# A change to a kernel

A Trainium2 kernel in raw Bass. Each change is traced through the code before it is run; then its result is given, and at the end why.

## The inputs

From the reference program:

~~~python
D_MODEL = 1024
BATCH = 1
SEQ = 512
DEPTH = 1
DEC_BATCH = 1
DEC_SEQ = 256
PAST_LEN = 128
DIL_PAIRS = ((128, 1), (512, 4), (2048, 16))
N_DIL_GROUPS = 3
A_HEADS_PER_GROUP = 4
A_HEADS = N_DIL_GROUPS * A_HEADS_PER_GROUP
A_HEAD_DIM = 64
A_QKV = A_HEADS * A_HEAD_DIM
A_OUT = A_HEADS_PER_GROUP * A_HEAD_DIM
Q_BLOCK = 128
NEG_INF = -1e30
N_REL_BUCKETS = 32
REL_MAX_DISTANCE = 1024
GLA_HEADS = 4
GLA_K_WIDTH = D_MODEL // 2
GLA_V_WIDTH = D_MODEL
GLA_DK = GLA_K_WIDTH // GLA_HEADS
GLA_DV = GLA_V_WIDTH // GLA_HEADS
GATE_RANK = 16
GATE_TAU = 16.0
GLA_CHUNK = 64
N_GROUPS = 4
EXPERTS_PER_GROUP = 8
N_EXPERTS = N_GROUPS * EXPERTS_PER_GROUP
EXPERT_FF = 256
TOP_K_INNER = 2
EPS = 1e-6
SPLITS = (A_QKV, A_QKV, A_QKV, GLA_K_WIDTH, GLA_K_WIDTH, GLA_V_WIDTH, GLA_V_WIDTH, GATE_RANK, GATE_RANK, D_MODEL, D_MODEL)
IN_WIDTH = sum(SPLITS)
kernel_name = 'hybrid_dilated_gla_hmoe_encoder'
_drawn_inputs = setup_inputs
def setup_inputs(seed: int = 0) -> dict:
    key = jax.random.key(seed)
    ks = jax.random.split(key, 24)
    nrm = lambda k, shape, s: jax.random.normal(k, shape, jnp.float32) * s
    L = DEPTH
    return {
        'x_prompt': nrm(ks[0], (BATCH, SEQ, D_MODEL), 1.0),
        'x_sample': nrm(ks[1], (DEC_BATCH, DEC_SEQ, D_MODEL), 1.0),
        'norm_mix': 1.0 + nrm(ks[2], (L, D_MODEL), 0.02),
        'w_in': nrm(ks[3], (L, D_MODEL, IN_WIDTH), D_MODEL ** -0.5),
        'rel_bias': nrm(ks[4], (N_REL_BUCKETS, A_HEADS), 0.5),
        'w_gate_f': nrm(ks[5], (L, GATE_RANK, GLA_K_WIDTH), GATE_RANK ** -0.5),
        'b_gate_f': nrm(ks[6], (L, GLA_K_WIDTH), 0.1),
        'w_gate_b': nrm(ks[7], (L, GATE_RANK, GLA_K_WIDTH), GATE_RANK ** -0.5),
        'b_gate_b': nrm(ks[8], (L, GLA_K_WIDTH), 0.1),
        'gla_norm': 1.0 + nrm(ks[9], (L, GLA_DV), 0.02),
        'w_proj_a': nrm(ks[10], (L, A_OUT, D_MODEL), A_OUT ** -0.5),
        'w_proj_b': nrm(ks[11], (L, GLA_V_WIDTH, D_MODEL), GLA_V_WIDTH ** -0.5),
        'w_out': nrm(ks[12], (L, D_MODEL, D_MODEL), D_MODEL ** -0.5),
        'norm_moe': 1.0 + nrm(ks[13], (L, D_MODEL), 0.02),
        'w_router_group': nrm(ks[14], (L, D_MODEL, N_GROUPS), D_MODEL ** -0.5),
        'b_router_group': nrm(ks[15], (L, N_GROUPS), 0.01),
        'w_router_expert': nrm(ks[16], (L, D_MODEL, N_EXPERTS), D_MODEL ** -0.5),
        'b_router_expert': nrm(ks[17], (L, N_EXPERTS), 0.01),
        'w_exp_gate': nrm(ks[18], (L, N_EXPERTS, D_MODEL, EXPERT_FF), D_MODEL ** -0.5),
        'w_exp_up': nrm(ks[19], (L, N_EXPERTS, D_MODEL, EXPERT_FF), D_MODEL ** -0.5),
        'w_exp_down': nrm(ks[20], (L, N_EXPERTS, EXPERT_FF, D_MODEL), EXPERT_FF ** -0.5),
        'norm_final': 1.0 + nrm(ks[21], (D_MODEL,), 0.02),
    }
def setup_inputs(seed=0):
    import zlib
    import numpy as np
    out = dict(_drawn_inputs(seed))
    spreads = {}
    factors = {'gla_norm': 3.179,
     'b_router_group': 53.866,
     'b_router_expert': 10.261,
     'norm_final': 7.541}
    for name, (base, spread) in spreads.items():
        noise = np.random.default_rng([zlib.crc32(name.encode()), seed]).standard_normal(out[name].shape)
        drawn = base * np.exp(spread * noise) if base else spread * noise
        out[name] = __import__('jax').numpy.asarray(drawn.astype(out[name].dtype))
    for name, factor in factors.items():
        out[name] = (out[name] * factor).astype(out[name].dtype)
    return out
~~~

## The kernel

This version passes the check below. Parts that the changes do not touch are left out, as marked.

~~~python
from contextlib import ExitStack
import concourse.bass as bass
from concourse import mybir
F32, F32R, I32, U32 = mybir.dt.float32, mybir.dt.float32r, mybir.dt.int32, mybir.dt.uint32
ALU = mybir.AluOpType
ACT = mybir.ActivationFunctionType
AX = mybir.AxisListType
P = 128
D = 1024
KD = D // P
S_PROMPT, S_SAMPLE = 512, 256
T = S_PROMPT + S_SAMPLE
NT = T // P
HALF = T // 2
# ... lines 15 to 17 left out
HD = 64
AW = AH * HD
GH = 4
DK, DV = 128, 256
CH = 64
NCH = T // CH
RANK = 16
# ... lines 25 to 30 stand in the diff
NEG = -1e30
EPS = 1e-6
NBK = 32
VEC = 3 * P
NV = 1 + 2 * (NG - 1)
# ... lines 36 to 42 left out
GW = 256
class Jobs:
# ... lines 45 to 47 left out
    def new(self, engine):
        self.by.append(engine)
        self.count[engine] += 1
        self.evac.append(self.count[engine])
        return len(self.by) - 1
class Step:
    def __init__(self, kind=None, a=None, b=None, d=None, dest=None, first=None, g=None, h=None, half=None,
                 heads=None, i=None, k=None, ktiles=None, lo=None, n=None, nc=None, q=None, s=None, t=None,
                 u=None, width=None):
        self.kind, self.a, self.b, self.d, self.dest, self.first, self.g = kind, a, b, d, dest, first, g
        self.h, self.half, self.heads, self.i, self.k, self.ktiles, self.lo = h, half, heads, i, k, ktiles, lo
        self.n, self.nc, self.q, self.s, self.t, self.u, self.width = n, nc, q, s, t, u, width
        self.job = self.sc = self.pt = self.pv = self.hi = self.prev = self.seq = None
        self.which = {"kind": kind, "a": a, "d": d, "dest": dest, "first": first, "h": h, "i": i, "s": s}
def interleave(a, b):
    out, j = [], 0
    for i, s in enumerate(a):
        out.append(s)
        while j < len(b) and (j + 1) * len(a) <= (i + 1) * len(b) + len(b) - 1 and j * len(a) < (i + 1) * len(b):
            out.append(b[j])
            j += 1
    return out + b[j:]
def plan():
    steps = []
    S = Step
    def groups():
# ... lines 74 to 76 left out
        g += [("gate", 0)]
        for h in range(GH):
            g += [("qkb", h), ("vb", h)]
        g += [("og", h) for h in range(GH)]
        for m in range(4):
            g += [("ma", m), ("mb", m), ("pa", m), ("pb", m)]
# ... lines 83 to 85 left out
    gnum = {g: n for n, g in enumerate(glist)}
    def proj(name, idx):
        n = gnum[name, idx]
        r = []
        if name in ("q", "k"):
            r = [S(kind="ws", g=n, b=b, s=s, dest=(name, idx)) for b in range(2) for s in range(2)]
        elif name == "gate":
            r = [S(kind="ws", g=n, b=0, s=s, dest=(name, idx)) for s in range(2)]
        elif name in ("qkb", "ma", "pa", "mb", "pb"):
            r = [S(kind="ws", g=n, b=b, s=s, dest=(name, idx)) for b in range(2) for s in range(2)]
        elif name in ("v", "vb", "og", "out"):
            r = [S(kind="ts", g=n, i=i, dest=(name, idx)) for i in range(NT)]
        if n + 2 < len(glist):
            r.append(S(kind="w", g=n + 2))
        return r
    for i in range(NT + 2):
        if i < NT:
            if i < NV:
                steps.append(S(kind="vec", a=i))
            steps.append(S(kind="norm", i=i))
        if i == NT:
            steps.append(S(kind="w", g=0))
        if i >= 2:
            steps += [S(kind="hT", i=i - 2, half=h) for h in range(2)]
    steps.append(S(kind="w", g=1))
    steps += proj("q", 0) + proj("k", 0) + proj("v", 0)
    def units(a):
        u = []
        for first, n in SEQS:
            for t in range(n):
                i = first + t
                if a == 0:
                    lo, hi = (P // 2 if t == 0 else 0), (3 * P // 2 if t == n - 1 else 2 * P)
                    ktiles = [x for x in (i - 1, i, i + 1) if first <= x < first + n]
                    u += [S(a=a, i=i, heads=[h], lo=lo, width=hi - lo, ktiles=ktiles, first=first) for h in range(AH)]
                else:
                    u += [S(a=a, i=i, heads=[h, h + 2], lo=0, width=P, ktiles=[i], first=i) for h in range(2)]
# ... lines 123 to 125 left out
    for n, u in enumerate(flat):
        u.n = n
    for a in range(NG):
        r = []
        us = allu[a]
        for k in range(len(us) + 2):
            if k < len(us):
                r.append(S(kind="sc", u=us[k]))
            if 1 <= k <= len(us):
                r.append(S(kind="pt", u=us[k - 1]))
            if k >= 2:
                r.append(S(kind="pv", u=us[k - 2]))
                if a and (k == len(us) + 1 or us[k - 1].i != us[k - 2].i):
                    r.append(S(kind="natural", a=a, i=us[k - 2].i))
        if a + 1 < NG:
            other = proj("q", a + 1) + proj("k", a + 1) + proj("v", a + 1)
        else:
            other = proj("gate", 0) + proj("qkb", 0)
        steps += interleave(r, other)
    v = proj("vb", 0)
    z = [S(kind="z", h=0, d=d, s=s) for d in range(2) for s in range(2)]
    other = v[3:] + z
    steps += v[0:3] + [S(kind="comb")]
    for i in range(NT + 2):
        if i < NT:
            steps.append(S(kind="mix", i=i))
# ... lines 152 to 160 stand in the diff
            nc_ = 2 * n
            r += [S(kind="state", h=h, first=first, nc=nc_, t=t, d=d) for t in range(nc_ - 1) for d in range(2)]
            for t in range(n + 1):
                if t < n:
                    r.append(S(kind="intra", h=h, i=first + t, first=first, n=n))
# ... lines 166 to 184 stand in the diff
    steps += [S(kind="mixT", k=k) for k in range(KD - 2, KD)]
    for m in range(3):
        steps += proj("out", m)
    r = proj("out", 3)
    for i in range(NT + 2):
        if i >= 2:
            steps += [S(kind="h2T", i=i - 2, half=h) for h in range(2)]
        if i < NT:
            steps += [r[i], S(kind="norm2", i=i)]
        if i >= 2:
            steps.append(S(kind="router", i=i - 2))
    steps += [S(kind="route"), S(kind="rank"), S(kind="place"), S(kind="table")]
    jobs = Jobs()
    act_evacuates = {"q", "k", "v", "gate", "qkb", "vb", "og", "ma", "mb"}
    last_of_group = {}
    for s in steps:
        if s.kind in ("ws", "ts"):
            s.job = jobs.new("act" if s.dest[0] in act_evacuates else "dve")
            last_of_group[s.g] = s.job
        elif s.kind in ("vec", "pv", "z", "kot", "h2T"):
            s.job = jobs.new("act")
        elif s.kind in ("hT", "sc", "oaT", "state", "intra", "o", "obT", "router", "rank", "table"):
# ... lines 207 to 216 left out
    for s in steps:
        if s.kind in ("hT", "oaT", "obT"):
            n += 1
            s.hi = n
    prev = {}
    for s in steps:
        if s.kind == "state":
# ... lines 224 to 229 stand in the diff
    return steps, glist, gnum, flat, jobs, last_of_group
def build(nc, A, outs):
    steps, glist, gnum, units, jobs, last_of_group = plan()
    NU = len(units)
    full = steps
    find = lambda **kw: [s for s in full if all(s.which[k] == v for k, v in kw.items())]
    last_hT = find(kind="hT")[-1].job
    last_pb = last_of_group[gnum["pb", 3]]
    last_out = last_of_group[gnum["out", 3]]
    ctx = ExitStack()
    with ctx:
        BASE = 16512
        KB = 1024
        def at(name, shape, dtype, kb):
            off = BASE + int(kb * KB)
            size = 4
            for x in shape[1:]:
                size *= x
            assert off + size <= 229344, (name, off + size)
            return nc.alloc_sbuf_tensor_at(name, shape, dtype, offset=off)
# ... lines 250 to 262 left out
        gate_bias = const("gate_bias", [P, 2, GH])
# ... lines 264 to 272 left out
        gss = const("gss", [P, NT, GH])
        gstd = const("gstd", [P, NT, GH])
        grstd = const("grstd", [P, NT, GH])
        junk_gla = const("junk_gla", [P, DV])
# ... lines 277 to 292 left out
        o_att = at("o_att", [P, NT, NG, ROW], F32, 172)
        pad = at("pad", [P, 2, 3 * P], F32, 110)
        sc = at("sc", [P, 3, 512], F32, 193)
        ptr = at("ptr", [P, 3, 512], F32, 199)
        oaT_hi = at("oaT_hi", [P, 2, T], F32R, 104)
# ... lines 298 to 304 stand in the diff
        gT = at("gT", [2 * RANK, T], F32, 166)
        et = at("et", [P, 2, T], F32, 169)
        q_in = at("q_in", [P, 2, T], F32, 175)
        k_in = at("k_in", [P, 2, T], F32, 181)
        kot = at("kot", [P, 12, P], F32, 187)
# ... lines 310 to 316 stand in the diff
        mixf = at("mixf", [P, KD, T], F32, 116)
        mT_hi = at("mT_hi", [P, KD, T], F32R, 8)
        mT_lo = at("mT_lo", [P, KD, T], F32R, 32)
        x1 = at("x1", [P, NT, D], F32, 140)
        junk2 = at("junk2", [P, D], F32, 164)
# ... lines 322 to 327 left out
        def route(name, shape, dtype=F32):
# ... lines 329 to 359 left out
        before = route("before", [P, NT + 1, NE])
# ... lines 361 to 378 left out
        kinds = ("gate", "up", "down")
        m_raw, m_hi, m_lo = {}, {}, {}
        for n, x in enumerate(kinds):
# ... lines 382 to 414 left out
        act_evac, dve_evac = sem("act_evac"), sem("dve_evac")
# ... lines 416 to 421 left out
        softplus, cum, e1, qin, e2, kin, e3, ko = (sem(x) for x in ("softplus", "cum", "e1", "qin", "e2", "kin", "e3", "ko"))
        dd = sem("dd")
        gla_sq, gvar, gstd_done, ob_done = sem("gla_sq"), sem("gvar"), sem("gstd_done"), sem("ob_done")
# ... lines 425 to 472 left out
        def need(who, eng, s, value):
            if seen.get((eng, s.name), 0) < value:
                seen[eng, s.name] = value
                who.wait_ge(s, value)
        counts = {"act": 0, "dve": 0, "pool": 0}
        chains = {"act": act_chain, "dve": dve_chain, "pool": pool_chain}
        def evac_done(who, eng, job):
            by = jobs.by[job]
            need(who, eng, act_evac if by == "act" else dve_evac, jobs.evac[job])
        def evac_sem(job):
            return act_evac if jobs.by[job] == "act" else dve_evac
        MAX, SUM = slice(AW, AW + AH), slice(AW + AH, ROW)
        def by_class(dst, src, half):
            parts = []
            for first, n in SEQS:
                lo, hi = max(first * P, half * HALF), min((first + n) * P, (half + 1) * HALF)
                if lo < hi:
                    u0, cnt = (lo - first * P) // n, (hi - lo) // n
                    d = dst[:, first * P:(first + n) * P].rearrange("p (r u) -> p r u", r=n)
                    parts.append((d[:, :, u0:u0 + cnt],
                                  src[:, lo - half * HALF:hi - half * HALF].rearrange("p (u r) -> p r u", r=n)))
# ... lines 494 to 501 left out
        def group_parts(g):
            name, a = glist[g]
            w_in = A["w_in"][0]
            cols = {"q": C_QA, "k": C_KA, "v": C_VA, "vb": C_VB, "og": C_OG, "ma": C_MA, "mb": C_MB}
            if name in cols:
                return [(w_in[:, cols[name] + GW * a:cols[name] + GW * (a + 1)], KD, 0, GW)]
            if name == "gate":
                return [(w_in[:, C_GATE:C_GATE + 2 * RANK], KD, 0, 2 * RANK)]
            if name == "qkb":
                return [(w_in[:, C_QB + DK * a:C_QB + DK * (a + 1)], KD, 0, DK),
                        (w_in[:, C_KB + DK * a:C_KB + DK * (a + 1)], KD, DK, DK)]
            src = {"pa": A["w_proj_a"], "pb": A["w_proj_b"], "out": A["w_out"]}[name][0]
            return [(src[:, GW * a:GW * (a + 1)], 2 if name == "pa" else KD, 0, GW)]
# ... lines 515 to 528 left out
        def _(sp):
# ... lines 530 to 551 left out
            for s in steps:
                if s.kind == "w":
                    for g in (0, 1) if s.g == 0 else (s.g + 1,) if s.g + 1 < len(glist) else ():
                        if g >= 2:
                            need(sp, E_, wlo_done, g - 1)
                        for src, kb, c0, n in group_parts(g):
                            sp.dma_start(raw[:, g % 2, 0:kb, c0:c0 + n],
                                         src.rearrange("(k p) n -> p k n", p=P)).then_inc(raw_in[g % 2], 16)
# ... lines 560 to 593 left out
            src = {"gate": A["w_exp_gate"][0].rearrange("e (k p) n -> p e k n", p=P),
# ... lines 595 to 631 left out
        def _(pool):
# ... lines 633 to 650 left out
            link(pool.memset(mask_f[0:CH, CH:P], 0))
            link(pool.memset(mask_b[CH:P, 0:CH], 0))
            link(pool.memset(scan_mask[:, :], 1.0))
            link(pool.memset(scan_mask[:, :].rearrange("p (c t) -> p c t", t=CH)[:, :, 0:1], 0.0))
# ... lines 655 to 657 left out
            for s in steps:
                if s.kind == "w":
                    gs[0] = s.g + 1
                    g = s.g
                    if g == 2:
# ... lines 663 to 665 left out
                        link(pool.memset(pad[:, :, 0:CH], 0.0))
                        pool.memset(pad[:, :, 3 * P - CH:3 * P], 0.0).then_inc(pad_zero, 1)
# ... lines 668 to 677 left out
                elif s.kind == "comb" or (s.kind == "z" and s.h and s.d == 0 and s.s == 0):
                    h = s.h or 0
                    if h == 0:
# ... lines 681 to 683 left out
                        link(pool.memset(ptg[:, :, :], 0.0))
                    else:
                        need(pool, E_, mm, find(kind="z", h=h - 1)[-1].job + 1)
                    pool.dma_start(wgate[0:RANK, 0, :], A["w_gate_f"][0][:, h * DK:(h + 1) * DK]).then_inc(wg_in, 16)
                    pool.dma_start(wgate[RANK:2 * RANK, 1, :], A["w_gate_b"][0][:, h * DK:(h + 1) * DK]).then_inc(wg_in, 16)
                elif s.kind == "gstat":
                    need(pool, E_, mm, find(kind="o")[-1].job + 1)
                    pool.dma_start(g_gla[:, :], bcast(A["gla_norm"], DV)).then_inc(ggla_in, 16)
                elif s.kind == "mixT" and s.k < KD - 2:
# ... lines 693 to 698 left out
                elif s.kind == "norm2" and s.i == 0:
# ... lines 700 to 714 left out
            for e, x in ((0, "gate"), (0, "up"), (0, "down"), (1, "gate")):
# ... lines 716 to 719 left out
            evac_done(pool, E_, find(kind="table")[0].job)
# ... lines 721 to 724 left out
            def lo_gate(e, p, r, copied):
                pool.wait_ge(w_hi_done["gate"], e + 1)
                pool.wait_ge(x_copied, copied)
                pool.tensor_tensor(m_lo["gate"][:, r], m_raw["gate"][:, r], m_hi["gate"][:, p].bitcast(F32),
                                   ALU.subtract).then_inc(w_lo_done["gate"], 1)
# ... lines 730 to 744 left out
            def tile(e, p, k, r, u):
                if ahead(e, 3):
                    pool.wait_ge(w_lo_done["gate"], e + 2)
# ... lines 748 to 753 left out
            def beyond_tile(e, j, k, u):
                pool.wait_ge(w_lo_done["gate"], e)
# ... lines 756 to 770 left out
        def _(act):
# ... lines 772 to 777 left out
            def hi_weights(x, e, p, ring, r, u):
# ... lines 779 to 781 left out
                act.activation(m_hi[x][:, p], m_raw[x][:, r], ACT.Copy).then_inc(w_hi_done[x], 1)
            for s in steps:
                k = s.kind
                if k == "w":
# ... lines 786 to 790 left out
                    act.activation(w_hi[:, g % 2, 0:kb, 0:n], raw[:, g % 2, 0:kb, 0:n], ACT.Copy).then_inc(whi_done, 1)
                elif k == "vec":
                    need(act, E_, mm, s.job + 1)
                    act.activation(vecs[:, s.a, :], bank(s.job)[0:AH, 0:VEC], ACT.Copy)\
                       .then_inc(act_evac, 1)
                elif k == "norm":
# ... lines 797 to 802 left out
                elif k in ("hT", "oaT", "obT"):
                    need(act, E_, mm, s.job + 1)
                    if k == "hT":
                        out, src = hT_hi[:, 4 * s.half:4 * s.half + 4, s.i * P:(s.i + 1) * P], bank(s.job)[:, :]
                    elif k == "oaT":
                        out, src = oaT_hi[:, :, s.i * P:(s.i + 1) * P], bank(s.job)[:, 0:2 * P]
                    else:
                        out, src = obT_hi[:, 2 * s.h:2 * s.h + 2, s.i * P:(s.i + 1) * P], bank(s.job)[:, 0:2 * P]
                    act.activation(out, src.rearrange("p (k t) -> p k t", t=P), ACT.Copy).then_inc(hi_done, 1)
                elif k in ("ws", "ts") and jobs.by[s.job] == "act":
                    name, a = s.dest
                    need(act, E_, mm, s.job + 1)
                    b_ = bank(s.job)
                    if k == "ws":
                        src, tok = b_[:, 0:HALF], slice(s.s * HALF, (s.s + 1) * HALF)
                        if name in ("q", "k"):
                            x = qk[:, a % 2, s.b + (2 if name == "k" else 0), :]
                            for out, part in (by_class(x, src, s.s) if a else [(x[:, tok], src)]):
                                ins = act.activation(out, part, ACT.Copy, scale=HD ** -0.5 if name == "q" else 1.0)
                            ins.then_inc(act_evac, 1)
                        elif name == "gate":
                            act.activation(gT[:, tok], b_[0:2 * RANK, 0:HALF], ACT.Copy).then_inc(act_evac, 1)
                        elif name == "qkb":
                            if a >= 2:
                                need(act, E_, ko, 2 * (a - 2) + 2)
                            act.activation(qkb[a % 2][:, s.b, tok], src, ACT.Copy).then_inc(act_evac, 1)
                        else:
                            if a:
                                need(act, E_, dve_evac, jobs.evac[last_of_group[gnum["pb", a - 1]]])
                            act.activation((sga if name == "ma" else sgb)[:, s.b, tok], src, ACT.Sigmoid)\
                               .then_inc(act_evac, 1)
                    else:
                        src = b_[:, 0:GW]
# ... lines 836 to 847 stand in the diff
                    for hh, h in enumerate(u.heads):
                        if u.a == 0:
                            if u.n >= 2:
                                need(act, E_, mm, units[u.n - 2].pt + 1)
                            out = pad[:, u.n % 2, CH + u.lo:CH + u.lo + u.width]
# ... lines 853 to 858 left out
                elif k == "pt" and jobs.by[s.job] == "act":
# ... lines 860 to 862 left out
                    act.activation(ptr[:, u.n % 3, 0:n], bank(s.job)[:, 0:n], ACT.Copy).then_inc(act_evac, 1)
                elif k == "pv":
# ... lines 865 to 867 left out
                    act.activation(o_att[:, u.i, u.a, 0:AW].rearrange("p (h d) -> p h d", d=HD)[:, hs, :],
                                   bank(s.job)[:, 0:nh * HD].rearrange("p (h d) -> p h d", d=HD), ACT.Copy)\
                       .then_inc(act_evac, 1)
                elif k == "comb":
                    need(act, E_, comb_neg, 1)
                    act.activation(nmx[:, :, :, :], o_att[:, :, :, MAX], ACT.Exp).then_inc(comb_exp, 1)
                elif k == "z":
                    need(act, E_, mm, s.job + 1)
                    if s.h:
                        need(act, E_, ko, 2 * s.h)
                    act.activation(zt[:, s.d, s.s * HALF:(s.s + 1) * HALF], bank(s.job)[:, 0:HALF], ACT.Identity,
                                   bias=gate_bias[:, s.d, s.h:s.h + 1]).then_inc(act_evac, 1)
                elif k == "decay":
                    h = s.h
                    if h:
                        need(act, E_, mm, find(kind="kot", h=h - 1)[-1].job + 1)
                    for d in range(2):
                        need(act, E_, act_evac, jobs.evac[find(kind="z", h=h, d=d, s=1)[0].job])
# ... lines 886 to 890 left out
                    for d in range(2):
                        act.activation(et[:, d, :], et[:, d, :], ACT.Ln, bias=1.0).then_inc(softplus, 1)
                    for d in range(2):
                        need(act, E_, cum, 2 * h + d + 1)
# ... lines 895 to 900 stand in the diff
                    for d in range(2):
                        need(act, E_, dd, 2 * h + d + 1)
                        act.activation(et[:, d, :], et[:, d, :], ACT.Exp, scale=1.0 / 16).then_inc(e3, 1)
                elif k == "kot":
                    need(act, E_, mm, s.job + 1)
                    act.activation(kot[:, 4 * s.q:4 * s.q + 4, :].rearrange("p a b -> p (a b)"), bank(s.job)[:, :],
                                   ACT.Copy).then_inc(act_evac, 1)
                elif k == "o":
                    need(act, E_, dve_evac, jobs.evac[s.job])
                    need(act, E_, gla_sq, s.seq)
                    act.activation(junk_gla[:, :], o_gla[:, s.i, s.h * DV:(s.h + 1) * DV], ACT.Square,
                                   accum_out=gss[:, s.i, s.h:s.h + 1]).then_inc(gla_sq, 1)
                elif k == "gstat":
                    need(act, E_, gvar, 1)
                    act.activation(gstd[:, :, :], grstd[:, :, :], ACT.Sqrt).then_inc(gstd_done, 1)
                elif k == "mixT":
                    need(act, E_, mm, last_of_group[gnum["mb", 3]] + 1)
                    need(act, E_, dve_evac, jobs.evac[last_of_group[gnum["pb", s.k // 2]]])
                    act.activation(mT_hi[:, s.k, :], mixf[:, s.k, :], ACT.Copy).then_inc(mhi_done, 1)
                elif k == "norm2":
                    i = s.i
                    need(act, E_, dve_evac, jobs.evac[find(kind="ts", dest=("out", 3), i=i)[0].job])
# ... lines 923 to 926 left out
                elif k == "h2T":
                    need(act, E_, mm, s.job + 1)
                    act.activation(h2T[:, s.i % 2, 4 * s.half:4 * s.half + 4, :],
                                   bank(s.job)[:, :].rearrange("p (k t) -> p k t", t=P), ACT.Copy).then_inc(act_evac, 1)
                elif k == "route":
                    need(act, E_, mm, last_out + 1)
                    need(act, E_, mlo_done, KD)
                    hi_weights("gate", 0, 0, 2, 0, 0)
# ... lines 935 to 942 left out
            def hi_x(e, p, ring):
# ... lines 944 to 946 left out
                for half in range(2):
                    ins = act.activation(m_xT_hi[:, p, 4 * half:4 * half + 4, :],
                                         psum[B_XT[half]][:, :].rearrange("p (k t) -> p k t", t=P), ACT.Copy)
                ins.then_inc(xt_hi, 1)
            def silu(e, p, ring):
# ... lines 952 to 954 left out
                act.activation(m_sil[:, p, :], psum[B_GU[p]][:, 0:FF], ACT.Silu).then_inc(silu_done, 1)
            def hi_a(e, p, ring):
# ... lines 957 to 959 left out
                act.activation(m_aT_hi[:, p, :, :], psum[B_AT[p]][:, 0:2 * P].rearrange("p (k t) -> p k t", t=P), ACT.Copy)\
# ... lines 961 to 963 left out
            def tile(e, p, k, r, u):
                silu(e, p, 2)
                if ahead(e, 2):
                    hi_weights("gate", e + 2, p, 2, *later(r, u, 2))
# ... lines 968 to 987 left out
        def _(pe):
            E_ = "pe"
            def claim(s):
                if s.job >= BANKS:
                    evac_done(pe, E_, s.job - BANKS)
            def product3(out, pairs, split=None):
                n = len(pairs)
                for j, (l_hi, l_lo, r_hi, r_lo) in enumerate(pairs):
                    if split is not None:
                        need(pe, E_, split, j + 1)
                    pe.matmul(out, l_hi, r_hi, start=j == 0, stop=False)
                    pe.matmul(out, l_hi, r_lo, start=False, stop=False)
                    ins = pe.matmul(out, l_lo, r_hi, start=False, stop=j == n - 1)
# ... lines 1001 to 1007 stand in the diff
                if k == "vec":
                    need(pe, E_, rel_in, 32)
                    need(pe, E_, consts, 1)
                    ins = pe.matmul(b_[0:AH, 0:VEC], relx[:, (s.a + 1) // 2 * AH:((s.a + 1) // 2 + 1) * AH], onehot[:, s.a, :],
# ... lines 1012 to 1018 left out
                elif k in ("ws", "ts"):
                    g, (name, a) = s.g, s.dest
                    kb, n = group_shape(g)
                    need(pe, E_, wlo_done, g + 1)
                    x_hi, x_lo = {"pa": (oaT_hi, oaT_lo), "pb": (obT_hi, obT_lo), "out": (mT_hi, mT_lo)}\
                        .get(name, (hT_hi, hT_lo))
                    if name == "pa":
                        evac_done(pe, E_, find(kind="oaT")[-1].job)
                    elif name == "pb":
                        evac_done(pe, E_, find(kind="obT")[-1].job)
                    elif name != "out":
                        evac_done(pe, E_, last_hT)
# ... lines 1031 to 1036 left out
                    else:
                        def tokens(x):
                            if name != "v" or s.dest[1] == 0:
# ... lines 1040 to 1045 left out
                elif k == "sc":
                    u = s.u
                    evac_done(pe, E_, last_of_group[gnum["k", u.a]])
                    k0 = P * (u.i - 1) + CH + u.lo if u.a == 0 else u.first * P
                    for hh, h in enumerate(u.heads):
                        rows = slice(HD * (h % 2), HD * (h % 2) + HD)
                        ins = pe.matmul(b_[:, hh * u.width:(hh + 1) * u.width],
                                        qk[rows, u.a % 2, h // 2, u.i * P:(u.i + 1) * P],
                                        qk[rows, u.a % 2, 2 + h // 2, k0:k0 + u.width], start=True, stop=True)
                elif k == "pt":
                    u = s.u
                    need(pe, E_, probs, u.n + 1)
                    if u.a == 0:
                        need(pe, E_, pad_zero, 1)
                        src = [pad[:, u.n % 2, (t - u.i + 1) * P:(t - u.i + 2) * P] for t in u.ktiles]
                    else:
                        src = [sc[:, u.n % 3, (hh * len(u.ktiles) + j) * P:(hh * len(u.ktiles) + j + 1) * P]
                               for hh in range(len(u.heads)) for j in range(len(u.ktiles))]
                    for j, x in enumerate(src):
                        ins = pe.transpose(b_[:, j * P:(j + 1) * P], x, ident[:, :])
                elif k == "pv":
                    u = s.u
                    evac_done(pe, E_, u.pt)
                    evac_done(pe, E_, last_of_group[gnum["v", u.a]])
                    nk = len(u.ktiles)
                    for hh, h in enumerate(u.heads):
                        for j, t in enumerate(u.ktiles):
# ... lines 1073 to 1079 left out
                elif k == "z":
                    need(pe, E_, wg_in, 32 * (s.h + 1))
                    evac_done(pe, E_, last_of_group[gnum["gate", 0]])
                    ins = pe.matmul(b_[:, 0:HALF], wgate[:, s.d, :], gT[:, s.s * HALF:(s.s + 1) * HALF],
                                    start=True, stop=True)
                elif k == "kot":
                    for j in range(4):
                        d, t = divmod(4 * s.q + j, NT)
                        need(pe, E_, ko, 2 * s.h + d + 1)
                        ins = pe.transpose(b_[:, j * P:(j + 1) * P], et[:, d, t * P:(t + 1) * P], ident[:, :])
                elif k == "state":
                    evac_done(pe, E_, find(kind="kot", h=s.h)[-1].job)
# ... lines 1092 to 1098 stand in the diff
                    tok = slice(s.i * P, (s.i + 1) * P)
                    for d in range(2):
                        ins = pe.matmul(b_[:, d * P:(d + 1) * P], k_in[:, d, tok], q_in[:, d, tok], start=True, stop=True)
                elif k == "o":
                    it = find(kind="intra", h=s.h, i=s.i)[0]
                    evac_done(pe, E_, it.job)
                    stt = find(kind="state", h=s.h, first=s.first)
                    evac_done(pe, E_, stt[-1].job)
                    nch = 2 * s.n
                    parts = []
                    for half in range(2):
                        c = 2 * (s.i - s.first) + half
                        tok = slice(s.i * P + half * CH, s.i * P + (half + 1) * CH)
                        if c > 0:
# ... lines 1113 to 1125 stand in the diff
                elif k == "h2T":
                    need(pe, E_, h2_done, s.i + 1)
                    for c in range(4):
                        ins = pe.transpose(b_[:, c * P:(c + 1) * P],
                                           h2[:, s.i, (4 * s.half + c) * P:(4 * s.half + c + 1) * P], ident[:, :])
                elif k == "router":
                    need(pe, E_, moe_in, 5 * 16)
                    evac_done(pe, E_, find(kind="h2T", i=s.i)[-1].job)
# ... lines 1134 to 1153 left out
            def gate_up(e, p, r, ring):
# ... lines 1155 to 1157 left out
                for n, x in enumerate(("gate", "up")):
# ... lines 1159 to 1182 left out
            need(pe, E_, act_evac, jobs.count["act"])
# ... lines 1184 to 1201 left out
        def _(dve):
            E_ = "dve"
            def mark(ins):
                counts["dve"] += 1
                ins.then_inc(dve_chain, 1)
            def settle():
                need(dve, E_, dve_chain, counts["dve"])
# ... lines 1209 to 1223 stand in the diff
                        continue
                    b_ = bank(s.job)
                if k == "w" and dve_splits(s.g):
                    g = s.g
# ... lines 1228 to 1233 left out
                elif k == "mixT" and s.k >= KD - 2:
# ... lines 1235 to 1238 left out
                elif k == "norm":
                    i = s.i
                    need(dve, E_, sq_done, i + 1)
                    dve.tensor_scalar(rstd[:, i:i + 1], ss[:, i:i + 1], 1.0 / D, EPS, ALU.mult, ALU.add).then_inc(var_done, 1)
# ... lines 1243 to 1245 left out
                    dve.scalar_tensor_tensor(xin[:, i, :], xin[:, i, :], rstd[:, i:i + 1], g_mix[:, :],
                                             ALU.mult, ALU.mult).then_inc(xn_done, 1)
                elif k in ("hT", "oaT", "obT"):
# ... lines 1249 to 1258 left out
                elif k in ("ws", "ts"):
                    name, a = s.dest
                    need(dve, E_, mm, s.job + 1)
                    if name == "pa":
                        tok = slice(s.s * HALF, (s.s + 1) * HALF)
                        evac_done(dve, E_, last_of_group[gnum["ma", a]])
                        dve.tensor_tensor(sga[:, s.b, tok], sga[:, s.b, tok], b_[:, 0:HALF], ALU.mult).then_inc(dve_evac, 1)
                    elif name == "pb":
                        tok = slice(s.s * HALF, (s.s + 1) * HALF)
                        evac_done(dve, E_, last_of_group[gnum["mb", a]])
                        evac_done(dve, E_, last_of_group[gnum["pa", a]])
                        link(dve.tensor_tensor(sgb[:, s.b, tok], sgb[:, s.b, tok], b_[:, 0:HALF], ALU.mult))
# ... lines 1271 to 1276 left out
                elif k == "sc":
# ... lines 1278 to 1282 left out
                    for hh, h in enumerate(u.heads):
# ... lines 1284 to 1292 left out
                    dve.tensor_scalar(nmx[:, u.i, u.a, hs], o_att[:, u.i, u.a, MAX][:, hs], -1.0, None,
                                      ALU.mult).then_inc(neg_max, 1)
# ... lines 1295 to 1299 left out
                elif k == "comb":
# ... lines 1301 to 1312 left out
                    link(dve.tensor_tensor(wgrp[:, :, :, :], nmx[:, :, :, :], sm, ALU.mult))
# ... lines 1314 to 1316 left out
                    for a in range(NG):
                        mark(dve.tensor_tensor(wgrp[:, :, a, :], nmx[:, :, a, :], cden[:, :, :], ALU.mult))
                elif k == "mix":
                    i = s.i
                    settle()
                    for a in range(NG):
                        x = o_att[:, i, a, 0:AW].rearrange("p (h d) -> p h d", d=HD)
                        wv = wgrp[:, i, a, :].rearrange("p (h o) -> p h o", o=1).broadcast_to([P, AH, HD])
                        mark(dve.tensor_tensor(x, x, wv, ALU.mult))
                    settle()
                    o0, o1, o2 = (o_att[:, i, a, 0:AW] for a in range(NG))
                    link(dve.tensor_tensor(o0, o0, o1, ALU.add))
# ... lines 1329 to 1336 stand in the diff
                    settle()
# ... lines 1338 to 1343 stand in the diff
                        if h:
                            need(dve, E_, mm, find(kind="o", h=h - 1)[-1].job + 1)
                        dve.scalar_tensor_tensor(q_in[:, d, :], q, DK ** -0.5, et[:, d, :], ALU.mult, ALU.mult).then_inc(qin, 1)
                    for d in range(2):
                        need(dve, E_, e2, 2 * h + d + 1)
                        dve.tensor_tensor(k_in[:, d, :], kk, et[:, d, :], ALU.mult).then_inc(kin, 1)
                        need(dve, E_, kin, 2 * h + d + 1)
                        b = chunks(zt[:, d, :])
                        at_ = CH - 1 if d == 0 else 0
                        dve.tensor_tensor(chunks(et[:, d, :]), b[:, :, at_:at_ + 1].broadcast_to([P, NCH, CH]), b,
                                          ALU.subtract).then_inc(dd, 1)
                    for d in range(2):
                        need(dve, E_, e3, 2 * h + d + 1)
                        dve.tensor_tensor(et[:, d, :], kk, et[:, d, :], ALU.mult).then_inc(ko, 1)
                elif k == "state":
                    need(dve, E_, mm, s.job + 1)
                    c = 2 * s.first + (s.t if s.d == 0 else s.nc - 1 - s.t)
                    if s.t == 0:
                        dve.tensor_copy(st[:, s.d, 0, :], b_[:, 0:DV]).then_inc(dve_evac, 1)
                    else:
                        need(dve, E_, dve_evac, jobs.evac[s.prev])
                        dve.scalar_tensor_tensor(st[:, s.d, s.t, :], st[:, s.d, s.t - 1, :], dec[:, s.h % 2, s.d, c:c + 1],
                                                 b_[:, 0:DV], ALU.mult, ALU.add).then_inc(dve_evac, 1)
                elif k == "intra":
                    need(dve, E_, mm, s.job + 1)
                    p = ptg[:, s.seq % 2, :]
                    link(dve.copy_predicated(p, mask_f[:, :], b_[:, 0:P]))
                    dve.copy_predicated(p, mask_b[:, :], b_[:, P:2 * P]).then_inc(dve_evac, 1)
                elif k == "o":
                    need(dve, E_, mm, s.job + 1)
                    dve.tensor_copy(o_gla[:, s.i, s.h * DV:(s.h + 1) * DV], b_[:, 0:DV]).then_inc(dve_evac, 1)
                elif k == "gstat":
                    need(dve, E_, gla_sq, NT * GH)
                    dve.tensor_scalar(grstd[:, :, :], gss[:, :, :], 1.0 / DV, EPS, ALU.mult, ALU.add).then_inc(gvar, 1)
# ... lines 1378 to 1380 left out
                elif k == "norm2":
                    i = s.i
                    need(dve, E_, sq2, i + 1)
                    dve.tensor_scalar(rstd[:, i:i + 1], ss[:, i:i + 1], 1.0 / D, EPS, ALU.mult, ALU.add).then_inc(var2, 1)
# ... lines 1385 to 1387 left out
                    dve.scalar_tensor_tensor(h2[:, i, :], x1[:, i, :], rstd[:, i:i + 1], g_moe[:, :],
                                             ALU.mult, ALU.mult).then_inc(h2_done, 1)
# ... lines 1390 to 1397 left out
                elif k == "route":
                    settle()
                    need(dve, E_, dve_evac, jobs.evac[find(kind="router")[-1].job])
# ... lines 1401 to 1414 left out
                    link(dve.tensor_tensor(le, le, in_group, ALU.mult))
                    link(dve.tensor_scalar(sel[:, :, :], sel[:, :, :], -1.0, 3e38, ALU.add, ALU.mult))
# ... lines 1417 to 1442 left out
                    link(dve.tensor_tensor(pair_w[:, :, 0], g_at[:, :], p_grp[:, :], ALU.mult))
                    link(dve.tensor_tensor(pair_w[:, :, 1], pair_w[:, :, 0], ratio[:, :], ALU.mult))
# ... lines 1445 to 1448 left out
                elif k == "place":
                    settle()
                    need(dve, E_, dve_evac, jobs.evac[find(kind="rank")[0].job])
# ... lines 1452 to 1455 left out
                    link(dve.tensor_tensor_scan(over_end[:, :], ones[:, 0:NE], n_over_e[:, :], 0.0, ALU.mult, ALU.add))
                    link(dve.tensor_tensor(shift[:, :], over_end[:, :], n_over_e[:, :], ALU.subtract))
                    link(dve.tensor_tensor(shift[:, :], shift[:, :], iota_row[:, 0:NE], ALU.subtract))
                    link(dve.tensor_scalar(shift[:, :], shift[:, :], float(NE - 1), float(P), ALU.add, ALU.mult))
                    sh = shift[:, :].rearrange("p (o n) -> p o n", o=1).broadcast_to([P, NT, NE])
                    it = iota_row[:, 0:NE].rearrange("p (o n) -> p o n", o=1).broadcast_to([P, NT, NE])
                    link(dve.scalar_tensor_tensor(both[:, :, :], rank[:, :, :], float(P), sh, ALU.is_ge, ALU.mult))
                    link(dve.tensor_tensor(both[:, :, :], both[:, :, :], rank[:, :, :], ALU.add))
                    link(dve.scalar_tensor_tensor(both[:, :, :], it, float(P), both[:, :, :], ALU.mult, ALU.add))
                    for j in range(2):
                        link(dve.tensor_tensor(hot[j][:, :, :], hot[j][:, :, :], both[:, :, :], ALU.mult))
# ... lines 1467 to 1472 left out
                    link(dve.tensor_scalar(slot_f[:, :, :], slot_f[:, :, :], 1.0 / P, None, ALU.mult))
                    need(dve, E_, h2_out, 16 * NT)
                    need(dve, E_, mm, find(kind="h2T")[-1].job + 1)
# ... lines 1476 to 1481 left out
                    dve.tensor_tensor(both_of(slot_hot), both_of(slot_is), wide(iota_tok[:, :], 2 * EVEN),
                                      ALU.mult).then_inc(place_done, 1)
# ... lines 1484 to 1491 left out
                elif k == "table":
                    need(dve, E_, mm, s.job + 1)
                    link(dve.tensor_scalar(tab0[:, :], b_[:, 0:SLOTS], 0.0, float(SKIP), ALU.is_equal, ALU.mult))
# ... lines 1495 to 1507 left out
            def gated(e, p, ring):
                dve.wait_ge(silu_done, e + 1)
                if not (isinstance(e, int) and e < ring):
                    dve.wait_ge(at_mm, e + (1 - ring))
                dve.tensor_tensor(m_a[:, p, :], m_sil[:, p, :], psum[B_GU[p]][:, FF:2 * FF], ALU.mult).then_inc(a_done, 1)
# ... lines 1513 to 1528 left out
            def tile(e, p, k, r, u):
                gated(e, p, 2)
# ... lines 1531 to 1539 left out
            def beyond_tile(e, j, k, u):
# ... lines 1541 to 1543 left out
                gated(e, 0, 1)
# ... lines 1545 to 1547 left out
            for step in range(NT + 1):
# ... lines 1549 to 1557 left out
                if step:
# ... lines 1559 to 1563 left out
                    dve.scalar_tensor_tensor(y_fin[:, i, :], x1[:, i, :], rstd[:, i:i + 1], g_fin[:, :],
                                             ALU.mult, ALU.mult).then_inc(fin_done, 1)
# ... lines 1566 to 1588 left out
def kernel(**inputs):
# ... lines 1590 to 1595 left out
    A = {name: nc.dram_tensor(f"in_{name}", a.shape, mybir.dt.from_np(a.dtype), kind="ExternalInput").ap()
# ... lines 1597 to 1602 left out
~~~

## The check

Each version is built for the chip and then run in the instruction-level simulator with its race detector on. The run must end, and the outputs must be finite and agree with the reference within bounds. A version can fail by a data race, a semaphore race, a deadlock, NaN or inf, wrong values, a read of memory that it has not written, or a refusal by the build. The simulator fills memory that was never written with NaN and refuses most reads of bytes that still belong to an earlier tile. The race detector takes semaphore waits and drains, with what follows from them, as order. Queue order serves between TensorE's matmuls and transposes, except in the row-tile case below; on another engine it does not order a compute instruction's write after an earlier compute instruction's read, whatever the distance. It also counts as data races, when nothing orders them, two engines on one PSUM bank and 32-partition quadrant, reads included; two matmuls from different row tiles of one tiling mode into one bank and quadrant; and two Pool instructions in which different Q7 cores both read or both write the same 16 partitions, the cores being counted from each operand's start partition. A wait on an engine's compute instruction covers its earlier compute instructions. Most reads of SBUF or PSUM bytes last written under another tensor's name are refused, padding included.

## Change 1, to the kernel above

~~~diff
--- before.py
+++ after.py
@@ -25,6 +25,7 @@
 NE, NGRP, EPG, FF = 32, 4, 8, 256
 NR = NGRP + NE
 WRING = 3
+SGR = 4
 OVER = 11
 SLOTS = NE + OVER
 EVEN = SLOTS + SLOTS % 2
@@ -152,9 +153,6 @@
         if i >= 2:
             steps.append(S(kind="oaT", i=i - 2))
         steps += other[i:i + 1]
-    def chain(h):
-        r = [S(kind="z", h=h, d=d, s=s) for d in range(2) for s in range(2)] if h else []
-        return r + [S(kind="decay", h=h)]
     def heavy(h):
         r = [S(kind="kot", h=h, q=q) for q in range(3)]
         for first, n in SEQS:
@@ -166,19 +164,28 @@
                 if t:
                     r.append(S(kind="o", h=h, i=first + t - 1, first=first, n=n))
         return r
+    steps += [S(kind="decay", h=0), S(kind="decay2", h=0)] + proj("qkb", 1)
     for h in range(GH):
-        steps += chain(h)
-        if h:
-            steps += proj("vb", h)
+        r = heavy(h)
         if h + 1 < GH:
-            steps += proj("qkb", h + 1)
-        steps += heavy(h)
+            steps += [S(kind="z", h=h + 1, d=d, s=s) for d in range(2) for s in range(2)]
+            steps += interleave(r[0:3] + [S(kind="decay", h=h + 1)] + r[3:], proj("vb", h + 1))
+            steps.append(S(kind="decay2", h=h + 1))
+            steps += proj("qkb", h + 2) if h + 2 < GH else proj("og", 0)
+        else:
+            steps += interleave(r, proj("og", 1))
     steps.append(S(kind="gstat"))
-    for h in range(GH):
+    obT = lambda h: [S(kind="obT", h=h, i=i) for i in range(NT)]
+    for h in (2, 3):
         r = proj("og", h)
-        steps += r[:NT] + [S(kind="obT", h=h, i=i) for i in range(NT)] + r[NT:]
+        for i in range(NT):
+            steps += [r[i], S(kind="ob", h=h, i=i), S(kind="ob", h=h - 2, i=i)]
+            if h == 3:
+                steps.append(obT(0)[i])
+        steps += r[NT:]
+    steps += interleave(obT(1) + obT(2) + obT(3), proj("ma", 0) + proj("mb", 0))
     for m in range(4):
-        for name in ("ma", "mb", "pa", "pb"):
+        for name in ("ma", "mb", "pa", "pb") if m else ("pa", "pb"):
             steps += proj(name, m)
             if m == 3 and name == "mb":
                 steps += [S(kind="mixT", k=k) for k in range(KD - 2)]
@@ -224,6 +231,8 @@
             s.prev = prev.get(s.d)
             prev[s.d] = s.job
     for n, s in enumerate([s for s in steps if s.kind == "o"]):
+        s.seq = n
+    for n, s in enumerate([s for s in steps if s.kind == "ob"]):
         s.seq = n
     for n, s in enumerate([s for s in steps if s.kind == "intra"]):
         s.seq = n
@@ -298,7 +307,9 @@
         oaT_lo = at("oaT_lo", [P, 2, T], F32R, 110)
         o_gla = at("o_gla", [P, NT, D], F32, 116)
         qkb = [at("qkb0", [P, 2, T], F32, 148), at("qkb1", [P, 2, T], F32, 140)]
-        vb = at("vb", [P, NT, DV], F32, 154)
+        vb0 = at("vb", [P, NT, DV], F32, 154)
+        vb = [vb0[:, :, :], o_gla[:, :, (GH - 1) * DV:GH * DV]]
+        og_kept = [at("og0", [P, NT, DV], F32, 154), at("og1", [P, NT, DV], F32, 148)]
         ptg = at("ptg", [P, 2, P], F32, 146)
         wgate = at("wgate", [2 * RANK, 2, P], F32, 147)
         zt = at("zt", [P, 2, T], F32, 160)
@@ -310,7 +321,7 @@
         st = at("st", [P, 2, 7, DV], F32, 193)
         obT_hi = at("obT_hi", [P, KD, T], F32R, 140)
         obT_lo = at("obT_lo", [P, KD, T], F32R, 164)
-        sg = at("sg", [P, 2, DV], F32, 188)
+        sg = at("sg", [P, SGR, DV], F32, 203)
         g_gla = at("g_gla", [P, DV], F32, 190)
         sga = at("sga", [P, 2, T], F32, 191)
         sgb = at("sgb", [P, 2, T], F32, 197)
@@ -836,12 +847,15 @@
                         if name == "v":
                             act.activation(va[:, a % 2, s.i, :], src, ACT.Copy).then_inc(act_evac, 1)
                         elif name == "vb":
-                            act.activation(vb[:, s.i, :], src, ACT.Copy).then_inc(act_evac, 1)
+                            act.activation(vb[a % 2][:, s.i, :], src, ACT.Copy).then_inc(act_evac, 1)
                         else:
-                            n = NT * a + s.i
-                            if n >= 2:
-                                need(act, E_, ob_done, n - 1)
-                            act.activation(sg[:, n % 2, :], src, ACT.Silu).then_inc(act_evac, 1)
+                            n = NT * (a - 2) + s.i
+                            if a == 1:
+                                need(act, E_, ko, 2 * 2 + 2)
+                            if n >= SGR:
+                                need(act, E_, ob_done, find(kind="ob", h=2 + (n - SGR) // NT, i=(n - SGR) % NT)[0].seq + 1)
+                            act.activation(og_kept[a][:, s.i, :] if a < 2 else sg[:, n % SGR, :], src, ACT.Silu)\
+                               .then_inc(act_evac, 1)
                 elif k == "sc":
                     u = s.u
                     need(act, E_, neg_max, u.n + 1)
@@ -895,6 +909,8 @@
                         last = zt[:, d, :].rearrange("p (c t) -> p c t", t=CH)[:, :, (CH - 1 if d == 0 else 0)]
                         act.activation(et[:, d, :], zt[:, d, :], ACT.Exp, scale=1.0 / 16).then_inc(e1, 1)
                         act.activation(dec[:, h % 2, d, :], last, ACT.Exp, scale=1.0 / 16).then_inc(e1, 1)
+                elif k == "decay2":
+                    h = s.h
                     for d in range(2):
                         need(act, E_, qin, 2 * h + d + 1)
                         act.activation(et[:, d, :], zt[:, d, :], ACT.Exp, scale=-1.0 / 16).then_inc(e2, 1)
@@ -1001,7 +1017,7 @@
                 return ins
             for s in steps:
                 k = s.kind
-                if k in ("w", "norm", "natural", "comb", "mix", "decay", "gstat", "mixT", "norm2", "route", "place"):
+                if k in ("w", "norm", "natural", "comb", "mix", "decay", "decay2", "ob", "gstat", "mixT", "norm2", "route", "place"):
                     continue
                 claim(s)
                 b_ = bank(s.job)
@@ -1092,7 +1108,7 @@
                     evac_done(pe, E_, last_of_group[gnum["vb", s.h]])
                     c = 2 * s.first + (s.t if s.d == 0 else s.nc - 1 - s.t)
                     rows = slice(CH * (c % 2), CH * (c % 2) + CH)
-                    ins = pe.matmul(b_[:, 0:DV], kot[rows, s.d * NT + c // 2, :], vb[rows, c // 2, :],
+                    ins = pe.matmul(b_[:, 0:DV], kot[rows, s.d * NT + c // 2, :], vb[s.h % 2][rows, c // 2, :],
                                     start=True, stop=True)
                 elif k == "intra":
                     need(pe, E_, kin, 2 * s.h + 2)
@@ -1113,13 +1129,13 @@
                             parts.append((half, q_in[:, 0, tok], st[:, 0, c - 1, :]))
                         if c < nch - 1:
                             parts.append((half, q_in[:, 1, tok], st[:, 1, nch - 2 - c, :]))
-                    pe.matmul(b_[:, 0:DV], ptg[:, it.seq % 2, :], vb[:, s.i, :], start=True, stop=False,
+                    pe.matmul(b_[:, 0:DV], ptg[:, it.seq % 2, :], vb[s.h % 2][:, s.i, :], start=True, stop=False,
                               skip_group_check=True)
                     for j, (half, l, r) in enumerate(parts):
                         ins = pe.matmul(b_[half * CH:(half + 1) * CH, 0:DV], l, r, start=False,
                                         stop=j == len(parts) - 1, skip_group_check=True)
                 elif k == "obT":
-                    need(pe, E_, ob_done, NT * s.h + s.i + 1)
+                    need(pe, E_, ob_done, find(kind="ob", h=0, i=s.i)[0].seq + 1 if s.h == 0 else GH * NT)
                     for c in range(2):
                         x = s.h * DV + c * P
                         ins = pe.transpose(b_[:, c * P:(c + 1) * P], o_gla[:, s.i, x:x + P], ident[:, :])
@@ -1209,15 +1225,17 @@
             def link(ins):
                 mark(ins)
                 settle()
+            chunks = lambda x: x.rearrange("p (c t) -> p c t", t=CH)
             wide = lambda x, n: x.rearrange("p (i o) -> p i o", o=1).broadcast_to([P, NT, n])
             for s in steps:
                 k = s.kind
-                if k == "ts" and s.dest[0] == "og":
-                    h, i = s.dest[1], s.i
+                if k == "ob":
+                    h, i = s.h, s.i
                     x = o_gla[:, i, h * DV:(h + 1) * DV]
                     link(dve.scalar_tensor_tensor(x, x, grstd[:, i, h:h + 1], g_gla[:, :], ALU.mult, ALU.mult))
-                    evac_done(dve, E_, s.job)
-                    dve.tensor_tensor(x, x, sg[:, (NT * h + i) % 2, :], ALU.mult).then_inc(ob_done, 1)
+                    evac_done(dve, E_, find(kind="ts", dest=("og", h), i=i)[0].job)
+                    gate = og_kept[h][:, i, :] if h < 2 else sg[:, (NT * (h - 2) + i) % SGR, :]
+                    dve.tensor_tensor(x, x, gate, ALU.mult).then_inc(ob_done, 1)
                     continue
                 if s.job is not None:
                     if jobs.by[s.job] != "dve":
@@ -1329,8 +1347,6 @@
                     dve.tensor_tensor(o0, o0, o2, ALU.add).then_inc(oa_done, 1)
                 elif k == "decay":
                     h = s.h
-                    q, kk = qkb[h % 2][:, 0, :], qkb[h % 2][:, 1, :]
-                    chunks = lambda x: x.rearrange("p (c t) -> p c t", t=CH)
                     for d in range(2):
                         need(dve, E_, softplus, 2 * h + d + 1)
                         mark(dve.scalar_tensor_tensor(zt[:, d, :], zt[:, d, :], 0.0, et[:, d, :], ALU.min, ALU.subtract))
@@ -1338,6 +1354,9 @@
                     for d in range(2):
                         x = zt[:, d, :] if d == 0 else zt[:, d, ::-1]
                         dve.tensor_tensor_scan(x, scan_mask[:, :], x, 0.0, ALU.mult, ALU.add).then_inc(cum, 1)
+                elif k == "decay2":
+                    h = s.h
+                    q, kk = qkb[h % 2][:, 0, :], qkb[h % 2][:, 1, :]
                     for d in range(2):
                         need(dve, E_, e1, 4 * h + 2 * d + 2)
                         evac_done(dve, E_, last_of_group[gnum["qkb", h]])
~~~

### Trace

1. Hunks in order.
 - `SGR = 4` is added.
 - `chain` goes.
 - The head loop is software-pipelined: z(h+1), decay(h+1) and vb(h+1) run around heavy(h). `decay2` and `ob` steps are new, obT(0) moves into the og(3) loop, and ma0/mb0 interleave with obT(1..3).
 - `ob` steps get a `seq`.
 - `vb` becomes two views, the odd one in `o_gla` columns 768:1024. `og_kept` sits at 154 and 148 KB.
 - `sg` becomes four slots at 203 KB.
 - ACT evacuates vb and og to the new places, with changed waits on `ko` and `ob_done`.
 - ACT decay is split after e1, and PE skips the new kinds.
 - PE reads `vb[s.h % 2]`, and the obT waits change.
 - DVE moves the og work into `ob` and splits decay before qin.

2. Weight order. A two-slot ring (`g % 2`) with `w` for n+2 after group n needs steps to consume groups in `glist` order. The list is gate, then (qkb h, vb h), og 0..3, then ma, mb, pa, pb per m. The new steps give qkb0, vb0, qkb1 | h=0: vb1, qkb2 | h=1: vb2, qkb3 | h=2: vb3, og0 | h=3: og1, then og2, og3, ma0, mb0, pa0, pb0, ma1. This matches. `interleave` keeps the order within `b` and returns `b[j:]`, so no step is lost. In the og(2), og(3) loop, `r[NT:]` adds the `w` step after the six tiles. The bodies of the `w` steps on Pool and DVE are partly left out; their group order is unchanged.

3. Bytes of the new tensors. `o_gla` is 6*1024*4 = 24 KB, 116..140. qkb1 is 140..146, ptg 146..147, wgate 147..148, qkb0 148..154, vb 154..160. og0 is 6*256*4 = 6 KB at 154..160 (over vb); og1 is 148..154 (over qkb0). `sg` is 4 KB at 203..207, over `st` 193..207, rows d=1, t=3..6. 207 KB plus 16512 ends at 228480, below 229344. sgb ends at 203, so it does not touch sg.

4. vb(1) and vb(3) in `o_gla`. Does any output tile land on live values? o(h, i) writes columns h*256..; for h=0,1,2 these are below 768. For h=3, `dve.tensor_copy(o_gla[:, s.i, s.h * DV:...])` overwrites vb[1] row i. Its readers are state with c//2 == i and o(3,i) itself. All states of that sequence precede its o steps, and DVE waits `mm >= s.job + 1`, which covers earlier PE work. Sequence 4..5 has its own rows, untouched by o(3,0..3). The `ob` steps start only after gstat. The name is `o_gla` on both sides. Closed.

5. Is vb(3) written while head 1 reads? ACT waits for the vb(3) job on `mm`, which PE issues during heavy(2), after all of heavy(1). vb(2) into vb0 comes in heavy(1), after heavy(0)'s reads. Closed the same way. For the first write, vb(1) in heavy(0), the earlier owner of 116..140 is on lines left out. PE's attention reads come before the job, so they are covered; the rest is unseen.

6. og0 over vb: og(0) follows decay2(3), so PE has finished heavy(2), the last use of vb0. Heavy(3) uses the odd view. og1 over qkb0: the last reader is DVE in decay2(2), whose last act increments `ko` to 6, and ACT has `need(act, E_, ko, 2 * 2 + 2)` = 6. Both are read by DVE after `evac_done` of the matching `ts` job, found by `dest` and `i`, both in `which`.

7. sg ring. n = 6*(a-2)+i; for a=0,1 it is negative, so no ring wait applies. Slots 0..3 are first written for og(2,0..3): the `mm` wait covers the PE reads of st in o(3), and PE had waited for the DVE writes. n=4 waits on ob(2,0), seq 0, value 1. n=9 waits on ob(2,5), seq 10, value 11. n=10 waits on ob(3,0), seq 12, value 13. n=11 waits on ob(3,1), seq 14, value 15. All belong to earlier steps. There is no cycle: DVE ob(3,4) waits for og(3,4), whose wait is on ob(3,0).

8. obT. obT(0,i) waits seq+1 = 2i+2 and comes after every ob(0,·). It writes obT_hi k=0,1 at 140..146 and obT_lo at 164..170. qkb1 was last read in decay2(3), and zt, gT and et are finished by kot(3). og0 and og1 (148..160) are not touched by obT(0). obT(1) writes 146..152 over og1, but PE waits `GH * NT` = 24, and ob(1,5) has seq 23, the last. obT(2) and obT(3) (152..164) have the same wait. Closed.

9. decay(h+1) inside heavy(h). et is overwritten by ACT after `need(act, E_, mm, find(kind="kot", h=h - 1)[-1].job + 1)`, and the step stands after the three kot steps. PE had waited on `ko`, so the DVE write is ordered too. zt: z(h+1) waits `ko >= 2*(h+1)`, which decay2(h) reaches before it in the list. That also covers the DVE dd reads and, through `dd` and `e3`, ACT's e2 reads.

10. dec. decay(h+1) writes `dec[:, (h+1)%2]` while state(h) reads the other half. The overwritten half belonged to head h-1; ACT waits `cum` of decay(h+1), which DVE posts after state(h-1). state(h) reads after decay2(h)'s e1 wait of 4h+4.

11. q_in and k_in. DVE writes them in decay2(h+1), behind `mm` of o(h)'s last job, so intra and o reads of head h are done. e2 on ACT waits `qin`. The values of `softplus`, `cum`, `e1`, `qin`, `e2`, `dd`, `e3` and `ko` still count per head in order, since each decay and decay2 comes once per head in head order. `q`, `kk` and `h` are defined in decay2, and `chunks` is hoisted.

12. wgate. Pool loads for z(1) after `mm` of z(0). PE waits `wg_in` 64, a total of all four DMAs. gT stays intact until obT_lo.

13. kot, st and ptg. kot(h+1) is evacuated after its own PE job, which follows state(h). For st, PE o(h) precedes state(h+1). ptg slot seq%2: o(t-2) precedes intra(t), also within the interleaved list.

14. PSUM. `claim` waits for the evacuation of job-8; evacuation numbers are in list order per engine, and every engine walks the list. og jobs are ACT's, so DVE skips them through `jobs.by`, and `ob` has no job. The job-kind chain is partly left out; decay2 and ob behave as decay does if nothing there rejects them.

15. ma0 and mb0 during obT: sga 191..197 and sgb 197..203 lie over kot and st, long finished by PE order. g_gla (190..191) and sg (203..207) are disjoint from them. The first mixf write, over o_gla, is pb's, which waits for the last obT.

16. Operand legality. `o_gla[:, :, 768:1024]` sliced again by rows, tile and columns is a plain unit-step AP with dim 0 as partitions, legal for an ACT write and a PE read.

17. Weighing. No printed line gives a race, a cycle or a stale read. The riskiest access is o(3,i) overwriting vb(3) in `o_gla`, closed by `need(dve, E_, mm, s.job + 1)` and by states preceding outputs in each sequence. Residual risk lies in the left-out `w` bodies and in the former owner of 116..140. The forecast is a pass.

Verdict before the run: it passes the check (chance of passing: 80 in 100).

### Result

The version passed the check.

## Why change 1 passed

A near version deadlocked:

~~~text
DeadlockException: Deadlock detected!
simulate(): machine quiescent with 13 timeline(s) still parked — deadlock:
  Core 0: ACT waits for DVE, DVE waits for ACT.
  The program has branches, so an instruction said to be still to come may never run.
  Core 0: ACT is stuck at I-1914 (Activation, kernel.py:855): ob_done (Sem151) is 5 and must be >= 13. DVE I-10539 (TensorTensor, kernel.py:1236) would add 1, but comes 3 instructions after I-10535, where DVE is stuck; 18 more instructions would add to it.
[cut]
~~~

From that version to this one:

~~~diff
--- before.py
+++ after.py
@@ -176,13 +176,13 @@
             steps += interleave(r, proj("og", 1))
     steps.append(S(kind="gstat"))
-    def gated(h, lag):
-        r = []
-        for i in range(NT + lag):
-            r += [S(kind="ob", h=h, i=i)] if i < NT else []
-            r += [S(kind="obT", h=h, i=i - lag)] if i >= lag else []
-        return r
-    steps += interleave(proj("og", 2), gated(0, 2))
-    steps += interleave(proj("og", 3), gated(1, NT))
-    steps += interleave(gated(2, 2) + gated(3, 2), proj("ma", 0) + proj("mb", 0))
+    obT = lambda h: [S(kind="obT", h=h, i=i) for i in range(NT)]
+    for h in (2, 3):
+        r = proj("og", h)
+        for i in range(NT):
+            steps += [r[i], S(kind="ob", h=h, i=i), S(kind="ob", h=h - 2, i=i)]
+            if h == 3:
+                steps.append(obT(0)[i])
+        steps += r[NT:]
+    steps += interleave(obT(1) + obT(2) + obT(3), proj("ma", 0) + proj("mb", 0))
     for m in range(4):
         for name in ("ma", "mb", "pa", "pb") if m else ("pa", "pb"):
@@ -232,4 +232,6 @@
             prev[s.d] = s.job
     for n, s in enumerate([s for s in steps if s.kind == "o"]):
+        s.seq = n
+    for n, s in enumerate([s for s in steps if s.kind == "ob"]):
         s.seq = n
     for n, s in enumerate([s for s in steps if s.kind == "intra"]):
@@ -852,5 +854,5 @@
                                 need(act, E_, ko, 2 * 2 + 2)
                             if n >= SGR:
-                                need(act, E_, ob_done, 2 * NT + n - SGR + 1)
+                                need(act, E_, ob_done, find(kind="ob", h=2 + (n - SGR) // NT, i=(n - SGR) % NT)[0].seq + 1)
                             act.activation(og_kept[a][:, s.i, :] if a < 2 else sg[:, n % SGR, :], src, ACT.Silu)\
                                .then_inc(act_evac, 1)
@@ -1134,5 +1136,5 @@
                                         stop=j == len(parts) - 1, skip_group_check=True)
                 elif k == "obT":
-                    need(pe, E_, ob_done, 2 * NT if s.h == 1 else NT * s.h + s.i + 1)
+                    need(pe, E_, ob_done, find(kind="ob", h=0, i=s.i)[0].seq + 1 if s.h == 0 else GH * NT)
                     for c in range(2):
                         x = s.h * DV + c * P
~~~

The place most likely to break is the four-slot `sg` ring. ACT may refill a slot only after DVE's `ob` step has used it, so the wait is safe here when that `ob` step precedes the refill in the step list, which both engines walk in order. Here `steps += [r[i], S(kind="ob", h=h, i=i), S(kind="ob", h=h - 2, i=i)]` puts it there. og(2,4) waits for ob(2,0), value 1; og(3,4) waits for ob(3,0), value 13. The `.seq + 1` lookup makes each value follow the real order.

The near version waited for `2 * NT + n - SGR + 1`, which is 13 at n=4. That is the count after ob(2,0), but `gated(2, 2)` stood after all of og(3). The message shows ACT short of 13 with `ob_done` at 5. Running `interleave` by hand over 7 and 12 items puts ob(0,0) to ob(0,4), obT(0,0) and obT(0,1) before og(2,4), with obT(0,2) next. DVE is therefore likely held in obT(0,2), waiting for ACT's `hi_done` copy, which stands behind og(2,4). The DVE lines of `obT` are left out, so that half is likely only. The deciding rule comes from the code: waits between in-order engines are free of a cycle when all of them point backward in the shared step list; one that points forward deadlocks if the other engine needs the waiting one before it gets there.

On a chip. No chip run of this version is shown, and a pass in the simulator leaves that open.

The trace in hindsight. The forecast was right. Step 7 decided it: its values 1, 11, 13 and 15 recount correctly for n = 4, 9, 10 and 11, and each awaited `ob` step stands earlier in the list. Step 8's 2i+2 and 24 also recount correctly. Step 7 tests for a cycle only through ob(3,4) and does not follow `obT`, where DVE depends on ACT; the backward placement closes that path as well. Steps 2, 5 and 14 rested partly on left-out lines: the `w` bodies, the former owner of 116..140 and the job-kind chain. The pass settles those doubts for the simulator only.

To carry over. When a change reorders steps that in-order engines share and a small ring guards a buffer, find for each refill the step whose increment meets its wait and confirm that it stands earlier in the list. Recompute the awaited count from the new order.
